# A change to a kernel

A Trainium2 kernel in raw Bass. Each change is traced through the code before it is run; then its result is given, and at the end why.

## The inputs

From the reference program:

~~~python
D_MODEL = 1024
BATCH = 1
SEQ = 512
DEPTH = 2
GRID_W = 64
CTX_LEN = 256
N_MIXERS = 4
MIX_CONV = 0
MIX_POOL = 1
MIX_MLA = 2
MIX_CHUNK = 3
BRANCH = D_MODEL
EPS = 1e-6
CONV_WIDTH = 31
POOL_WINDOWS = (2, 4, 8, 16)
POOL_GROUP = BRANCH // len(POOL_WINDOWS)
MLA_HEADS = D_MODEL // 128
MLA_NOPE = 128
MLA_ROPE = 64
MLA_V = 128
MLA_Q_RANK = 3 * D_MODEL // 8
MLA_KV_RANK = D_MODEL // 4
MLA_KVC = MLA_KV_RANK + MLA_ROPE
MLA_SCALE = (MLA_NOPE + MLA_ROPE) ** -0.5
ROPE_THETA = 10000.0
Q_BLOCK = 128
CHUNK = 128
CHUNK_GROUPS = 8
CHUNK_GC = BRANCH // CHUNK_GROUPS
N_MIXERS_2 = 2
FOURIER_GROUPS = 4
FOURIER_GROUP_DIM = D_MODEL // FOURIER_GROUPS
RET_HEADS = 4
RET_QK_DIM = D_MODEL // RET_HEADS
RET_V_DIM = 2 * RET_QK_DIM
RET_CHUNK = 128
ROPE_BASE = 10000.0
D_FF = -(-8 * D_MODEL // (3 * 256)) * 256
_drawn_inputs = setup_inputs
def setup_inputs(seed=0):
    out = dict(first_inputs(seed))
    for name, value in second_inputs(seed + 1).items():
        if name != "x":
            out[name + "_2"] = value
    return out
def setup_inputs(seed=0):
    import zlib
    import numpy as np
    out = dict(_drawn_inputs(seed))
    spreads = {}
    factors = {'norm_g': 3.66,
     'b_mod': 6.531,
     'cv_db': 8.0,
     'cv_ln_g': 8.0,
     'cv_ln_b': 24.666,
     'pl_scale': 6.11,
     'b_ada_2': 3.622,
     'norm_mix_g_2': 56.96,
     'norm_ffn_g_2': 7.585,
     'final_norm_g_2': 7.746,
     'b_ada_final_2': 4.284}
    for name, (base, spread) in spreads.items():
        noise = np.random.default_rng([zlib.crc32(name.encode()), seed]).standard_normal(out[name].shape)
        drawn = base * np.exp(spread * noise) if base else spread * noise
        out[name] = jnp.asarray(drawn.astype(out[name].dtype))
    for name, factor in factors.items():
        out[name] = (out[name] * factor).astype(out[name].dtype)
    return out
~~~

## The kernel

This version passes the check below. Parts that the changes do not touch are left out, as marked.

~~~python
from contextlib import ExitStack
import numpy as np
import concourse.bass as bass
from concourse import mybir
F32 = mybir.dt.float32
F32R = mybir.dt.float32r
ALU = mybir.AluOpType
ACT = mybir.ActivationFunctionType
P = 128
T = 512
D = 1024
DC = D // P
EPS = 1e-6
TAPS = 31
HALO = TAPS // 2
ROW = T + 2 * HALO
WINDOWS = (2, 4, 8, 16)
PAD = WINDOWS[-1] // 2
GROUPS = 4
GD = D // GROUPS
HEADS = 4
DK = D // HEADS
DV = 2 * DK
FF = -(-8 * D // (3 * 256)) * 256
FC = FF // P
PARTS = (8, 8, FC - 16)
SLOTS = 4
UNIT = 1024
MOD_COLS = 20 * DC
MOD_GROUPS = MOD_COLS // 4
MOD_1 = 12
V_C = 0
V_BIAS = V_C + 2 * DC
V_GAIN = V_BIAS + MOD_COLS
V_DW = V_GAIN + 7 * DC
V_DB = V_DW + TAPS * DC
V_LNG = V_DB + DC
V_LNB = V_LNG + DC
# ... lines 39 to 45 stand in the diff
G_START = 4
FIRST_PLACES = 10
BY_VECTOR = 2
def due(j, first):
    upto = lambda j: 0 if j < first else min(j + 1, 2 * (j - first + 1))
    return range(upto(j - 1), upto(j))
def sums_before(m):
    return max(m - 1, 1)
def starts(parts):
    at, found = 0, {}
    for name, n in parts:
        found[name] = at
        at += n
    return found, at
def head_order(of):
    out = []
    for h in range(HEADS):
        out += [of("qk", h), of("v", h), of("sc", h)]
        if 0 < h < HEADS - 1:
            out.append(of("ro", h - 1))
        out += [of("g", h), of("av", h)]
    return out + [of("ro", HEADS - 2), of("ro", HEADS - 1)]
# ... lines 68 to 83 left out
Z0, _ = starts(
# ... lines 85 to 87 left out
ZH = Z0["q2"] - Z0["q1"]
# ... lines 89 to 103 left out
H0 = {n: DC * i for i, n in enumerate((0, 1, 3, 4, 5, 6))}
TW = T // 2 + 2
TAPS_FIRST = TAPS + 1 + 4 * TAPS
TAPS_LEFT = TAPS_FIRST + 2 * (TAPS - PE_TAPS)
def build_program(nc, t):
    with ExitStack() as ctx:
        sem = lambda name: ctx.enter_context(nc.semaphore(name))
        sb = lambda name, shape, dt=F32: ctx.enter_context(nc.sbuf_tensor(name, shape, dt))
        w_raw = sb("w_raw", [P, SLOTS, UNIT])
        w_hi = sb("w_hi", [P, SLOTS, UNIT], F32R)
        w_lo = sb("w_lo", [P, SLOTS, UNIT], F32R)
        x = sb("x", [P, DC, T])
        h_hi = sb("h_hi", [P, DC, T], F32R)
        h_lo = sb("h_lo", [P, DC, T], F32R)
        f_hi = sb("f_hi", [P, 8, T], F32R)
        sq = sb("sq", [P, T])
        ssum = sb("ssum", [P, T])
        diag = sb("diag", [P, T])
        rb = sb("rb", [P, T])
        ident = sb("ident", [P, P])
        ones = sb("ones", [P, P])
        vec = sb("vec", [P, V_COLS])
        c_1 = sb("c_1", [P, DC])
        c_2 = sb("c_2", [P, DC])
        mraw = sb("mraw", [P, MOD_COLS])
        mtmp = sb("mtmp", [P, SLOTS])
# ... lines 130 to 135 stand in the diff
        sign = sb("sign", [P, 2])
        sh = sb("sh", [P, DC, 2], F32R)
        sh_raw = sb("sh_raw", [P, 4 * GROUPS])
        sh_sum = sb("sh_sum", [P, 2 * GROUPS])
        def phase(*parts, above=8 * T):
            with ExitStack() as s:
                if above:
# ... lines 143 to 149 stand in the diff
            ("cv_acc", [P, DC, T], F32), ("cv_g", [P, DC, T], F32))
        _, m_buf, z_buf, s_buf, pl_v, pl_s, pl_cnt, pl_g = phase(
            ("under_pl", [P, SLOTS * UNIT], F32),
            ("m_buf", [P, 2, T], F32), ("z_buf", [P, 2, T], F32), ("s_buf", [P, 2, T], F32),
            ("pl_v", [P, 2, T + 2 * PAD], F32), ("pl_s", [P, 2, T + 2 * PAD], F32),
            ("pl_cnt", [P, len(WINDOWS), T], F32), ("pl_g", [P, DC, T], F32))
        first_place = lambda n: (
            mods_ring[:, n, :] if n < SLOTS else
            cv_acc[:].rearrange("p (s c) n -> p s (c n)", s=SLOTS)[:, n - SLOTS, :] if n < 2 * SLOTS else
            cv_y[:, (n - 2 * SLOTS + 2) * UNIT:(n - 2 * SLOTS + 3) * UNIT] if n < FIRST_PLACES else
            first_place(n - FIRST_PLACES))
        c_diag = m_buf[:].rearrange("p a n -> p (a n)")
        fr_raw = s_buf[:, 1, :].rearrange("p (k n) -> p k n", k=2)
        _, _, fr_hi, fr_lo, ab_hi, ab_lo = phase(
            ("under_fr", [P, SLOTS * UNIT], F32), ("beside_fr", [P, 6 * T], F32),
            ("fr_hi", [P, 2, GD], F32R), ("fr_lo", [P, 2, GD], F32R),
            ("ab_hi", [P, 4, D], F32R), ("ab_lo", [P, 4, D], F32R))
        yh, sg, _, rot, mask, qk_hi, qk_lo, v_hi, v_lo = phase(
            ("yh", [P, 4, T], F32), ("sg", [P, 4, T], F32), ("beside_ret", [P, 4 * T], F32),
            ("rot", [P, 2, T], F32), ("mask", [P, T + 3 * P], F32),
            ("qk_hi", [P, 4, T], F32R), ("qk_lo", [P, 4, T], F32R),
# ... lines 171 to 173 left out
        ps = lambda name: ctx.enter_context(nc.psum_tensor(name, [P, T], F32))
        bank = [ps(f"bank{b}") for b in range(SLOTS)]
        ps_stat, ps_bc = ps("ps_stat"), ps("ps_bc")
        fr_bank = bank + [ps_bc, ps_stat] + bank[2:]
        c_all = ctx.enter_context(nc.psum_tensor("c_all", [P, 2 * T], F32))
        raw_in = [sem(f"raw_in{s}") for s in range(SLOTS)]
        mods_in = [sem(f"mods_in{s}") for s in range(SLOTS)]
        first_in = [sem(f"first_in{n}") for n in range(FIRST_PLACES)]
        x_in = [sem(f"x_in{b}") for b in range(4)]
        vec_in, cnt_in, fr_in, rot_in, mask_in, y_out = (
            sem(n) for n in ("vec_in", "cnt_in", "fr_in", "rot_in", "mask_in", "y_out"))
        hi_done = sem("hi_done")
        lo_done = sem("lo_done")
        unit_used = sem("unit_used")
        tile_done = sem("tile_done")
        left = [sem(f"left_bank{b}") for b in range(SLOTS)]
        zeroed, const_ready, c_ready = sem("zeroed"), sem("const_ready"), sem("c_ready")
        msum_step, msum_copied = sem("msum_step"), sem("msum_copied")
        c_diag_ready, c_all_done = sem("c_diag_ready"), sem("c_all_done")
        first_sum, first_mod, x_sum = sem("first_sum"), sem("first_mod"), sem("x_sum")
        rb_ready, xr_ready = sem("rb_ready"), sem("xr_ready")
        mod_step = sem("mod_step")
# ... lines 196 to 202 stand in the diff
            sem(n) for n in ("stat_done", "std_ready", "rstd_ready", "bc_done", "mean_done", "centered", "scaled"))
        m_ready, hh_ready, hl_ready = sem("m_ready"), sem("hh_ready"), sem("hl_ready")
        z_ready, zh_ready, zl_ready = sem("z_ready"), sem("zh_ready"), sem("zl_ready")
        halo_ready, y_ready, tap_done, ln_silu = sem("halo_ready"), sem("y_ready"), sem("tap_done"), sem("ln_silu")
        win_step, fr_const, fr_const_lo, ab_ready, vh_ready, rot_step = (
            sem(n) for n in ("win_step", "fr_const", "fr_const_lo", "ab_ready", "vh_ready", "rot_step"))
        out_ready = sem("out_ready")
        aff_ready, xa_hi, xa_lo, xa_used = sem("aff_ready"), sem("xa_hi"), sem("xa_lo"), sem("xa_used")
        sh_hi, sh_lo, sh_done, sh_copied, sh_ready = (
            sem(n) for n in ("sh_hi", "sh_lo", "sh_done", "sh_copied", "sh_ready"))
        def wait_unit(eng, name, n, i=0, per=SLOTS):
            eng.wait_ge(unit_used, per * i + (U0[name] + n + 1))
        def wait_left(eng, name, n, i=0, per=SLOTS):
            eng.wait_ge(left[n % SLOTS], (per // SLOTS) * i + ((R0[name] + n) // SLOTS + 1))
        def at(buf, i):
            return buf[:, i, :] if isinstance(i, int) else buf[:, bass.ds(i, 1), :].rearrange("p a n -> p (a n)")
        block = ctx.enter_context(nc.Block())
        @block.sync
        def _(sp):
            def four(name, a, first, width=UNIT, i=0, per_u=SLOTS, per_a=SLOTS, fresh=False):
                for s in range(SLOTS):
                    if not fresh:
                        sp.wait_ge(lo_done, per_u * i + (U0[name] + s + 1 - SLOTS))
                    src = a[bass.ds(per_a * i + (first + s), 1)].rearrange("a p n -> p (a n)")
                    sp.dma_start(w_raw[:, s, 0:width], src).then_inc(raw_in[s], 16)
            def later(name, n):
                U0[f"{name}+{n}"] = U0[name] + SLOTS * n
                return f"{name}+{n}"
            def mods(g, i=0, per=1):
                for s in range(SLOTS):
                    if isinstance(g, int) and g == G_START:
                        sp.wait_ge(first_sum, FIRST_PLACES + s + 1)
                    else:
                        sp.wait_ge(msum_step, SLOTS * per * i + (SLOTS * (g - 1 - G_START) + s + 1))
                    src = t["w_mods"][bass.ds(SLOTS * per * i + (SLOTS * g + s), 1)].rearrange("a p n -> p (a n)")
                    sp.dma_start(mods_ring[:, s, :], src).then_inc(mods_in[s], 16)
            def first_blocks(a, b):
                for n in range(a, b):
                    if n >= FIRST_PLACES:
                        sp.wait_ge(first_sum, n - FIRST_PLACES + 1)
                    sp.dma_start(first_place(n), t["w_mods"][n]).then_inc(first_in[n % FIRST_PLACES], 16)
            sp.dma_start(vec[:], t["vectors"]).then_inc(vec_in, 16)
            for b in range(4):
                sp.dma_start(x[:, 2 * b:2 * b + 2, :], t["x_t"][:, 2 * b:2 * b + 2, :]).then_inc(x_in[b], 16)
            first_blocks(0, 2 * BY_VECTOR)
            four("cv_ab", t["cv_ab"], 0, fresh=True)
            first_blocks(2 * BY_VECTOR, 2 * DC)
            mods(4)
# ... lines 251 to 256 stand in the diff
            four(later("cv_out", 0), t["cv_out"], 0)
            mods(6)
            four(later("cv_out", 1), t["cv_out"], SLOTS)
            mods(7)
            mods(8)
            mods(9)
            four(later("pl_v", 0), t["pl_v"], 0)
            sp.wait_ge(zl_ready, Z0["cv"] + DC)
            sp.dma_start(pl_cnt[:], t["pl_cnt"]).then_inc(cnt_in, 16)
            sp.dma_start(fr_raw, t["dft_feature"]).then_inc(fr_in, 16)
            four(later("pl_v", 1), t["pl_v"], SLOTS)
            mods(10)
            mods(11)
            four(later("pl_g", 0), t["pl_g"], 0)
            mods(12)
            four(later("pl_g", 1), t["pl_g"], SLOTS)
            mods(13)
            mods(14)
            mods(15)
            four("pl_grp", t["pl_grp"], 0, width=2 * GD)
            four(later("pl_out", 0), t["pl_out"], 0)
# ... lines 278 to 289 left out
            def ffn(layer, g):
                first_in = 0
                for p, n in enumerate(PARTS):
                    with sp.Fori(0, n // 2) as i:
# ... lines 294 to 300 left out
                    with sp.Fori(0, 2) as i:
# ... lines 302 to 309 left out
            def mask_load(h):
                sp.dma_start(mask[:], t["decay"][bass.ds(h, 1)].rearrange("a p n -> p (a n)")).then_inc(mask_in, 16)
            sp.wait_ge(zl_ready, Z0["f02"] + PARTS[2])
            sp.dma_start(rot[:], t["rotary"]).then_inc(rot_in, 16)
# ... lines 314 to 318 left out
            sp.wait_ge(zl_ready, Z0["p0"] + 4)
            mask_load(1)
            four("v1", t["ret"], 20)
            with sp.Fori(0, HEADS - 2) as h:
# ... lines 323 to 325 left out
                sp.wait_ge(zl_ready, ZH * h + (Z0["p1"] + 4))
# ... lines 327 to 332 left out
            for c in range(DC):
                sp.wait_ge(out_ready, c + 1)
                sp.dma_start(t["y_t"][:, c, :], x[:, c, :]).then_inc(y_out, 16)
            sp.wait_ge(y_out, 16 * DC)
        @block.gpsimd
        def _(pool):
# ... lines 339 to 347 left out
            def lo_part(u, s):
                pool.wait_ge(hi_done, u + 1)
                pool.tensor_tensor(w_lo[:, s, :], w_raw[:, s, :], w_hi[:, s, :].bitcast(F32),
# ... lines 351 to 356 left out
            pool.wait_ge(hl_ready, DC)
            rows = cv_y[:].rearrange("p (c n) -> p c n", c=DC)
            pool.memset(rows[:, :, 0:HALO], 0.0)
            pool.memset(rows[:, :, HALO + T:ROW], 0.0).then_inc(halo_ready, 1)
            def y_and_lo_parts(i, k):
                for q in range(2):
# ... lines 363 to 367 left out
                    at_y = (2 * i + q) * ROW + HALO
                    pool.tensor_tensor(cv_y[:, at_y:at_y + T], cv_g[:, 2 * q, :], cv_g[:, 2 * q + 1, :],
# ... lines 370 to 374 left out
            def tap(k):
                product = (sq, diag)[(k - 1) % 2]
                if k < ACT_TAPS:
                    pool.wait_ge(pool_tap, k)
                    pool.tensor_scalar(product[:], cv_y[:, ROW + k:ROW + k + T],
# ... lines 380 to 387 left out
            pool.tensor_scalar(cv_acc[:, 1, :], cv_y[:, ROW:ROW + T], vec[:, V_DW + 1:V_DW + 2],
# ... lines 389 to 412 left out
        def _(act):
            def refill(name, s, i=0, per=SLOTS):
# ... lines 415 to 419 left out
                act.activation(w_hi[:, u % SLOTS, :], w_raw[:, u % SLOTS, :], ACT.Copy).then_inc(hi_done, 1)
# ... lines 421 to 432 left out
            def norm(n):
                for c in range(DC):
                    act.wait_ge(m_ready, H0[n] + c + 1)
                    act.activation(h_hi[:, c, :], m_buf[:, c % 2, :], ACT.Identity,
                                   bias=mod[:, SHIFT[n] + c:SHIFT[n] + c + 1]).then_inc(hh_ready, 1)
            def hi(dst, q):
                act.activation(dst, z_buf[:, q, :], ACT.Copy).then_inc(zh_ready, 1)
            def shift_hi(n, scale):
                act.activation(sh[:, :, 0], mod[:, SHIFT[n]:SHIFT[n] + DC], ACT.Copy, scale=scale).then_inc(sh_hi, 1)
            def scaled_hi(dst, n, chunks):
                for c in chunks:
# ... lines 444 to 471 left out
            def first_hi(u):
                act.wait_ge(raw_in[u], 16)
                act.activation(w_hi[:, u, :], w_raw[:, u, :], ACT.Copy).then_inc(hi_done, 1)
            def first_h(c):
                bias = mod[:, c:c + 1]
                if c < BY_VECTOR:
                    act.wait_ge(m_ready, c + 1)
                    act.activation(h_hi[:, c, :], m_buf[:, c % 2, :], ACT.Identity, bias=bias).then_inc(hh_ready, 1)
# ... lines 480 to 483 left out
                act.wait_ge(hl_ready, max(c - 1, 1))
                act.activation(m[:], cv_g[:, c, :], ACT.Identity, bias=bias, scale=aff[:, c:c + 1]).then_inc(m_ready, 1)
                act.wait_ge(m_ready, c + 1)
                act.activation(h_hi[:, c, :], m[:], ACT.Copy).then_inc(hh_ready, 1)
# ... lines 488 to 498 left out
            def ab(i):
                for q in range(2):
# ... lines 501 to 503 left out
                    act.activation(cv_g[:, 2 * q, :], bank[2 * q][:], ACT.Copy).then_inc(left[2 * q], 1)
                    refill("cv_ab", 2 * q, i)
                    wait_unit(act, "cv_ab", 2 * q + 1, i)
                    act.activation(cv_g[:, 2 * q + 1, :], bank[2 * q + 1][:], ACT.Sigmoid).then_inc(left[2 * q + 1], 1)
# ... lines 508 to 512 left out
            def products(k, n):
                for m in range(k, k + n):
# ... lines 515 to 517 left out
                    act.activation((sq, diag)[(m - 1) % 2][:], cv_y[:, ROW + m:ROW + m + T], ACT.Copy,
                                   scale=vec[:, V_DW + DC * m + 1:V_DW + DC * m + 2]).then_inc(product_ready, 1)
            def gate_tile(j):
                wait_unit(act, "cv_g", j)
                act.activation(cv_g[:, j, :], bank[j % SLOTS][:], ACT.Silu).then_inc(left[j % SLOTS], 1)
# ... lines 523 to 553 left out
            for j in range(DC):
# ... lines 555 to 559 left out
                act.activation(pl_v[:, j % 2, PAD:PAD + T], bank[j % SLOTS][:], ACT.Copy).then_inc(left[j % SLOTS], 1)
# ... lines 561 to 563 left out
            for j in range(DC):
                wait_unit(act, "pl_g", j)
                act.activation(pl_g[:, j, :], bank[j % SLOTS][:], ACT.Silu).then_inc(left[j % SLOTS], 1)
# ... lines 567 to 586 left out
            for k in range(GROUPS):
# ... lines 588 to 593 left out
                u = bank[3 * k % SLOTS]
# ... lines 595 to 602 left out
                n = bank[(3 * k + 1) % SLOTS]
# ... lines 604 to 614 left out
            def ffn(layer, stat):
                for p, n in enumerate(PARTS):
                    name = f"in{layer}{p}"
                    with act.Fori(0, n // 2) as i:
                        for q in range(2):
                            wait_unit(act, name, 2 * q, i)
                            act.wait_ge(left[2 * q + 1], i + R0[name] // SLOTS)
                            act.activation(s_buf[:, q, :], bank[2 * q][:], ACT.Silu).then_inc(left[2 * q], 1)
# ... lines 623 to 631 left out
            def v_and_scores(h, n, first_refill):
                for s in range(first_refill if n else 3, 3):
                    refill(f"v{n}", s, h, UH)
                for j in range(4):
# ... lines 636 to 641 left out
                    act.activation(v_hi[:, j, :], bank[j][:], ACT.Copy).then_inc(vh_ready, 1)
# ... lines 643 to 646 left out
            def gate_silu(name, s, h=0):
                wait_unit(act, name, s, h, UH)
                act.activation(sg[:, s, :], bank[s][:], ACT.Silu).then_inc(left[s], 1)
                refill(name, s, h, UH)
            def copy_result(h, n):
                for j in range(4):
                    act.wait_ge(tile_done, 8 * h + (TD_HEAD + 8 * n + 4 + j + 1))
                    act.activation(yh[:, j, :], bank[j][:], ACT.Copy).then_inc(left[j], 1)
# ... lines 655 to 714 left out
            for c in range(DC):
                act.wait_ge(m_ready, H0[6] + c + 1)
# ... lines 717 to 719 left out
        def _(v):
# ... lines 721 to 750 left out
            def scaled_lo(dst_hi, dst_lo, stat, chunks):
                for c in chunks:
# ... lines 753 to 758 left out
            def norm(n, stat, lo=True):
# ... lines 760 to 764 left out
                for c in range(DC + 1):
                    if c < DC:
                        if c >= 2:
                            v.wait_ge(hl_ready if lo else out_ready, (H0[n] if lo else 0) + c - 1)
                        v.scalar_tensor_tensor(m_buf[:, c % 2, :], x[:, c, :], aff[:, c:c + 1], ps_bc[:],
                                               ALU.mult, ALU.mult).then_inc(m_ready, 1)
                    if c and lo:
                        v.wait_ge(hh_ready, H0[n] + c)
                        v.scalar_tensor_tensor(h_lo[:, c - 1, :], m_buf[:, (c - 1) % 2, :],
                                               mod[:, SHIFT[n] + c - 1:SHIFT[n] + c],
                                               h_hi[:, c - 1, :].bitcast(F32), ALU.add,
                                               ALU.subtract).then_inc(hl_ready, 1)
# ... lines 777 to 795 left out
            def z_free(z, i=0, per=0):
                if not isinstance(i, int) or per * i + z >= 2:
                    v.wait_ge(zl_ready, per * i + (z - 1))
            def lo(dst, hi, z, q, i=0, per=0):
                v.wait_ge(zh_ready, per * i + (z + 1))
                v.tensor_tensor(dst, z_buf[:, q, :], hi, ALU.subtract).then_inc(zl_ready, 1)
            def out(name, n, stat, per_unit=1, g=None, upto=2, ahead=None, first=0, shift=None):
                for j in range(DC):
# ... lines 804 to 808 left out
                    v.scalar_tensor_tensor(x[:, j, :], bank[j % SLOTS][:], gate(n, j), x[:, j, :],
# ... lines 810 to 834 left out
            def first_lo(c):
                v.wait_ge(hh_ready, c + 1)
                h = h_hi[:, c, :].bitcast(F32)
                if c < BY_VECTOR:
                    v.scalar_tensor_tensor(h_lo[:, c, :], m_buf[:, c % 2, :], mod[:, c:c + 1], h, ALU.add,
                                           ALU.subtract).then_inc(hl_ready, 1)
                else:
                    v.tensor_tensor(h_lo[:, c, :], (ps_stat, ps_bc)[c % 2][:], h, ALU.subtract).then_inc(hl_ready, 1)
# ... lines 843 to 870 left out
            def first_tap(q, c, k, bias=True):
                y, weight = cv_y[:, c * ROW + k:c * ROW + k + T], vec[:, V_DW + DC * k + c:V_DW + DC * k + c + 1]
# ... lines 873 to 877 left out
            def later_tap(q, c, k, out=None):
                if isinstance(k, int):
                    y, weight = cv_y[:, c * ROW + k:c * ROW + k + T], vec[:, V_DW + DC * k + c:V_DW + DC * k + c + 1]
                else:
                    y, weight = cv_y[:, bass.ds(k + c * ROW, T)], vec[:, bass.ds(DC * k + (V_DW + c), 1)]
# ... lines 883 to 897 left out
            for chunks in DVE_CHUNKS[1:]:
                first = PE_TAPS if chunks == DVE_CHUNKS[-1] else 0
                last = TAPS - 1
                v.wait_ge(y_ready, chunks[-1] + 1)
                for q, c in enumerate(chunks):
                    v.wait_ge(tap_done, done + (q - 1 if done > TAPS + 1 else 0))
                    first_tap(q, c, first)
                with v.Fori(first + 1, last) as k:
                    for q, c in enumerate(chunks):
                        v.wait_ge(tap_done, 2 * k + (done + q + 1 - 2 * (first + 1)))
                        later_tap(q, c, k)
                for q, c in enumerate(chunks):
# ... lines 910 to 913 left out
            v.wait_ge(pe_taps, 1)
            for q, c in enumerate(DVE_CHUNKS[-1]):
                v.wait_ge(tap_done, done + q - 1)
                v.tensor_tensor(cv_acc[:, c, :], bank[q][:], cv_acc[:, c, :], ALU.add).then_inc(tap_done, 1)
# ... lines 918 to 920 left out
            for c in range(DC + 1):
                if c < DC:
                    v.scalar_tensor_tensor(cv_acc[:, c, :], bank[2][:], -1.0 / D, cv_acc[:, c, :],
# ... lines 924 to 933 left out
            for c in range(DC + 2):
                if c < DC:
                    v.tensor_tensor(cv_acc[:, c, :], cv_acc[:, c, :], ps_bc[:], ALU.mult).then_inc(scaled, 1)
                if 1 <= c <= DC:
                    n = c - 1
                    v.wait_ge(ln_silu, n + 1)
                    z_free(Z0["cv"] + n)
                    v.tensor_tensor(z_buf[:, n % 2, :], cv_acc[:, n, :], cv_g[:, n, :], ALU.mult).then_inc(z_ready, 1)
                if c >= 2:
                    n = c - 2
                    lo(f_lo[:, n, :], f_hi[:, n, :].bitcast(F32), Z0["cv"] + n, n % 2)
# ... lines 945 to 954 left out
            v.wait_ge(hh_ready, 2 * DC)
            v.wait_ge(hl_ready, 2 * DC)
            c_diagonal(lambda k: c_2[:, k:k + 1])
            v.wait_ge(cnt_in, 16)
            for j in range(DC):
# ... lines 960 to 971 left out
                z_free(Z0["pv"] + j)
# ... lines 973 to 978 left out
                lo(f_lo[:, j, :], f_hi[:, j, :].bitcast(F32), Z0["pv"] + j, j % 2)
# ... lines 980 to 983 left out
            for j in range(DC + 1):
                if j < DC:
                    wait_unit(v, "pl_grp", j // 2)
                    wait_left(v, "pl_g", j)
                    z_free(Z0["pg"] + j)
                    v.scalar_tensor_tensor(z_buf[:, j % 2, :], bank[j % SLOTS][:], vec[:, V_POOL + j:V_POOL + j + 1],
                                           pl_g[:, j, :], ALU.mult, ALU.mult).then_inc(left[j % SLOTS], 1)
                if j:
                    n = j - 1
                    lo(h_lo[:, n, :], h_hi[:, n, :].bitcast(F32), Z0["pg"] + n, n % 2)
# ... lines 994 to 1008 left out
            def both_halves(q, sine):
                half, back = slice(0, T // 2 + 1), slice(1, T // 2)
# ... lines 1011 to 1015 left out
            for n in range(8):
                part = slice((n // 4) * T, (n // 4 + 1) * T)
# ... lines 1018 to 1021 left out
            for k in range(GROUPS):
                v.wait_ge(tile_done, 8 + 3 * k + 3)
                wait_left(v, "fr_2", 3 * k)
                for q in range(2):
                    z_free(Z0["fr"] + 2 * k + q)
                    done = (z_ready, left[(3 * k + 2) % SLOTS])[q]
                    both_halves(q, bank[(3 * k + 2) % SLOTS]).then_inc(done, 1)
                for q in range(2):
                    lo(f_lo[:, 2 * k + q, :], f_hi[:, 2 * k + q, :].bitcast(F32), Z0["fr"] + 2 * k + q, q)
# ... lines 1031 to 1034 left out
            def ffn(layer, n, stat, g=None):
                for p, chunks in enumerate(PARTS):
                    name, z0 = f"in{layer}{p}", Z0[f"f{layer}{p}"]
                    with v.Fori(0, chunks // 2) as i:
                        if g is not None:
                            sum_mods(g, i)
                        for q in range(2):
# ... lines 1042 to 1044 left out
                            v.tensor_tensor(z_buf[:, q, :], bank[2 * q + 1][:], s_buf[:, q, :],
                                            ALU.mult).then_inc(left[2 * q + 1], 1)
                            lo(at(f_lo, 2 * i + q), at(f_hi, 2 * i + q).bitcast(F32), z0 + q, q, i, 2)
                    if g is not None:
                        g += chunks // 2
# ... lines 1050 to 1059 left out
            def rotary(half, h, n):
                b0, b1 = bank[2 * half], bank[2 * half + 1]
                z0 = Z0["qk0"] + 2 * half if n == 0 else Z0[f"{'qk'[half]}{n}"]
# ... lines 1063 to 1086 left out
            def head_rest(h, n):
                for j in range(4):
                    v.wait_ge(vh_ready, 4 * h + (4 * n + j + 1))
                    v.tensor_tensor(v_lo[:, j, :], bank[j][:], v_hi[:, j, :].bitcast(F32),
                                    ALU.subtract).then_inc(left[j], 1)
                v.wait_ge(mask_in, 16 * h + 16 * (n + 1))
                for j in range(5):
                    if j < 4:
                        v.wait_ge(tile_done, 8 * h + (TD_HEAD + 8 * n + j + 1))
                        z_free(Z0[f"p{n}"] + j, h, ZH)
                        v.tensor_tensor(z_buf[:, j % 2, :], bank[j][:], mask[:, (3 - j) * P:(3 - j) * P + T],
                                        ALU.mult).then_inc(left[j], 1)
                    if j:
                        m = j - 1
                        lo(f_lo[:, 4 + m, :], f_hi[:, 4 + m, :].bitcast(F32), Z0[f"p{n}"] + m, m % 2, h, ZH)
            def head_add(h, n, tiles=range(DC)):
                for j in tiles:
                    wait_unit(v, f"ro{n}", j // 2, h, UH)
                    v.scalar_tensor_tensor(x[:, j, :], bank[j % SLOTS][:], gate(4, j), x[:, j, :],
# ... lines 1106 to 1127 left out
            def head_result(h, n, y_hi, y_lo):
                z0 = Z0[f"y{n}"]
# ... lines 1130 to 1168 left out
            out(f"ro{h}", 4, "n5", per_unit=2)
            norm(5, ST["n5"])
            ffn(1, 5, "n6")
            norm(6, ST["n6"], lo=False)
        @block.tensor
        def _(pe):
            def three(out, w_h, w_l, m_h, m_l, start, stop):
                pe.matmul(out, w_h, m_h, start=start, stop=False)
                pe.matmul(out, w_h, m_l, start=False, stop=False)
                return pe.matmul(out, w_l, m_h, start=False, stop=stop)
            def bank_ready(name, n, i=0, per=SLOTS):
                before = (R0[name] + n) // SLOTS
                if not isinstance(i, int) or before:
                    pe.wait_ge(left[n % SLOTS], (per // SLOTS) * i + before)
            def unit_ready(name, n, i=0, per=SLOTS):
                pe.wait_ge(lo_done, per * i + (U0[name] + n + 1))
            def tile(s, k, a_hi, a_lo, chunks, offset=0):
                w = slice((offset + k) * P, (offset + k + 1) * P)
                return three(bank[s][:], w_hi[:, s, w], w_lo[:, s, w], a_hi[:, k, :], a_lo[:, k, :],
                             k == 0, k == chunks - 1)
            def four_tiles(name, first, a_hi, a_lo, chunks=DC, i=0, ready=None, together=SLOTS, upto=None):
# ... lines 1190 to 1214 stand in the diff
            def columns(src, start, stop):
                for j in range(4):
                    last = pe.matmul(ps_stat[:, j:j + 1], src[:, j * P:(j + 1) * P], ones[:, 0:1],
                                     start=start and j == 0, stop=stop and j == 3)
                return last
            def stat(name, i=0, per=0):
                if name in AHEAD or name[0] == "h":
                    pe.wait_ge(sum_step, per * i + (SS0[name] + (4 if name[0] == "h" else DC)))
                    columns(ssum, True, True).then_inc(stat_done, 1)
                    return
                pe.wait_ge(sum_step, SS0[name] + DC - 1)
                columns(ssum, True, False)
                pe.wait_ge(sq_ready, SQ0[name] + DC)
                columns(sq, False, True).then_inc(stat_done, 1)
                keep_busy(BUSY["std"], ps_bc)
            def spread(s):
                pe.wait_ge(rstd_ready, s + 1)
                for j in range(4):
                    last = pe.matmul(ps_bc[:, j * P:(j + 1) * P], rstd[:, j:j + 1].to_broadcast([P, P]), ident[:],
                                     start=True, stop=True)
                last.then_inc(bc_done, 1)
            def mean(n):
                pe.wait_ge(sum_step, n)
                pe.matmul(ps_bc[:], ones[:], ssum[:], start=True, stop=True).then_inc(mean_done, 1)
            def out(name, a_hi, a_lo, ready, together=SLOTS):
                four_tiles(name, 0, a_hi, a_lo, ready=ready, together=together)
                four_tiles(name, SLOTS, a_hi, a_lo)
            def spread_c(n):
                for k in range(DC):
                    pe.wait_ge(c_diag_ready, DC * n + k + 1)
                    last = pe.matmul(c_all[:, k * P:(k + 1) * P], ones[:], c_diag[:, k * P:(k + 1) * P],
                                     start=True, stop=True)
                last.then_inc(c_all_done, 1)
            pe.wait_ge(const_ready, 1)
            spread_c(0)
            pe.wait_ge(x_sum, DC - 1)
            columns(ssum, True, True).then_inc(stat_done, 1)
            pe.wait_ge(vec_in, 16)
            keep_busy(BUSY["std"], bank[0])
            spread(ST["n0"])
            keep_busy(BUSY["first norm"], bank[0])
            four_tiles("cv_ab", 0, h_hi, h_lo, ready=h_part(0), upto=DC - 2)
            with pe.Fori(1, 4) as i:
# ... lines 1258 to 1268 stand in the diff
            pe.wait_ge(tap_done, TAPS_FIRST)
            for c in (0, 2, 3, 4, 5, 1, 6, 7):
                if c == 1:
                    pe.wait_ge(pool_tap, TAPS)
                if c >= 6:
                    pe.wait_ge(tap_done, TAPS_LEFT + c - 5)
                last = pe.matmul(bank[2][:], ones[:], cv_acc[:, c, :], start=c == 0, stop=c == DC - 1)
            last.then_inc(mean_done, 1)
            def pair_columns(c):
                pe.wait_ge(pair_sum, c + 1)
                columns(diag, c == 0, c == DC // 2 - 1).then_inc(stat_done if c == DC // 2 - 1 else sq_used, 1)
            between = {5: lambda: pair_columns(0), 8: lambda: pair_columns(1), 11: lambda: pair_columns(2),
                       14: lambda: pair_columns(3), 19: lambda: spread(ST["cv"])}
            for s in range(SLOTS):
                unit_ready("cv_g", SLOTS + s)
                bank_ready("cv_g", SLOTS + s)
                if s == 2:
                    pe.wait_ge(centered, DC)
                for k in range(DC):
                    last = tile(s, k, h_hi, h_lo, DC)
                    if k == DC - 1:
# ... lines 1290 to 1292 left out
            out("cv_out", f_hi, f_lo, z_part("cv"), together=2)
# ... lines 1294 to 1296 left out
            for name in ("pl_v", "pl_g"):
                for b in range(2):
                    four_tiles(name, SLOTS * b, h_hi, h_lo, ready=h_part(1) if (name, b) == ("pl_v", 0) else None)
# ... lines 1300 to 1302 left out
            for k in range(GROUPS):
                unit_ready("pl_grp", k)
                for d in range(2):
                    bank_ready("pl_grp", 2 * k + d)
                    for c in range(2):
                        w = slice(c * GD + d * P, c * GD + (d + 1) * P)
                        pe.wait_ge(zl_ready, Z0["pv"] + 2 * k + c + 1)
                        last = three(bank[(2 * k + d) % SLOTS][:], w_hi[:, k, w], w_lo[:, k, w],
                                     f_hi[:, 2 * k + c, :], f_lo[:, 2 * k + c, :], c == 0, c == 1)
                last.then_inc(unit_used, 1)
            out("pl_out", h_hi, h_lo, z_part("pg"), together=2)
            pe.wait_ge(fr_const_lo, 1)
            pe.wait_ge(sh_lo, SH[2])
            for cols, at_ in ((slice(0, P), ps_bc[:, 0:2 * GROUPS]), (slice(P, P + 1), ps_bc[0:1, 2 * GROUPS:4 * GROUPS])):
# ... lines 1317 to 1322 left out
            for k in range(DC):
                pe.wait_ge(xa_lo, XA0["n2"] + k + 1)
                gg, c = k % 4 // 2, k % 2
                for tok in range(4):
# ... lines 1327 to 1333 left out
                    cols = slice(tok * P, (tok + 1) * P)
# ... lines 1335 to 1342 left out
            for k in range(GROUPS):
# ... lines 1344 to 1346 left out
                for part in range(3):
                    n = 3 * k + part
                    bank_ready("fr_2", n)
                    rows = bank[n % SLOTS][0:1, 0:TW] if part == 1 else bank[n % SLOTS][:, 0:TW]
                    c = k * GD + (0, P, P)[part]
                    cols = slice(c, c + 1) if part == 1 else slice(c, c + P)
                    for s in range(4):
                        slot, at_ = (2 if part == 2 else 0) + s // 2, slice((s % 2) * TW, (s % 2 + 1) * TW)
# ... lines 1355 to 1357 left out
            out("fr_out", f_hi, f_lo, z_part("fr"), together=2)
# ... lines 1359 to 1361 left out
            def ffn(layer, n):
                for p, chunks in enumerate(PARTS):
                    name = f"in{layer}{p}"
                    if p == 0:
                        four_tiles(name, 0, h_hi, h_lo, ready=h_part(n))
                    with pe.Fori(1 if p == 0 else 0, chunks // 2) as i:
                        four_tiles(name, 0, h_hi, h_lo, i=i)
                    four_tiles(f"out{layer}{p}", 0, f_hi, f_lo, chunks, ready=z_part(f"f{layer}{p}"),
                               together=2)
                    four_tiles(f"out{layer}{p}", SLOTS, f_hi, f_lo, chunks)
# ... lines 1372 to 1383 left out
            def v_units(h, n, units):
                for u in units:
                    unit_ready(f"v{n}", u, h, UH)
                    for tok in range(4):
                        if u == 0:
                            bank_ready(f"v{n}", tok, h, RH)
                        for kk in range(2):
                            k, cols = 2 * u + kk, slice(tok * P, (tok + 1) * P)
                            last = three(bank[tok][:], h_hi[:, k, cols], h_lo[:, k, cols],
                                         w_hi[:, u, kk * DV:(kk + 1) * DV], w_lo[:, u, kk * DV:(kk + 1) * DV],
# ... lines 1394 to 1397 left out
            def first_v():
                for toks, units in (((0, 1), (0, 1)), ((0, 1), (2, 3)), ((2,), range(SLOTS)), ((3,), range(SLOTS))):
                    for tok in toks:
                        if units[0] == 0:
                            bank_ready("v0", tok)
                        for u in units:
                            if tok == 0:
                                unit_ready("v0", u)
                            for k in (2 * u, 2 * u + 1):
                                cols, w = slice(tok * P, (tok + 1) * P), slice(k % 2 * DV, (k % 2 + 1) * DV)
                                last = three(bank[tok][:], h_hi[:, k, cols], h_lo[:, k, cols], w_hi[:, u, w],
                                             w_lo[:, u, w], k == 0, k == DC - 1)
# ... lines 1410 to 1413 left out
            def scores(h, n):
                z = Z0["qk0"] + 4 if n == 0 else Z0[f"k{n}"] + 2
                pe.wait_ge(zl_ready, ZH * h + z)
                for j in range(4):
                    bank_ready(f"sc{n}", j, h, RH)
                    cols = slice(j * P, (j + 1) * P)
                    for c in range(2):
                        last = three(bank[j][:], qk_hi[:, 2 + c, cols], qk_lo[:, 2 + c, cols],
                                     qk_hi[:, c, :], qk_lo[:, c, :], c == 0, c == 1)
                    last.then_inc(tile_done, 1)
            def project_unit(h, n, u, y_hi, y_lo, tiles=(0, 1)):
                unit_ready(f"ro{n}", u, h, UH)
                for d in tiles:
                    bank_ready(f"ro{n}", 2 * u + d, h, RH)
                    for k in range(4):
                        w = slice((4 * d + k) * P, (4 * d + k + 1) * P)
                        last = three(bank[(2 * u + d) % SLOTS][:], w_hi[:, u, w], w_lo[:, u, w], y_hi[:, k, :],
# ... lines 1431 to 1433 left out
            def project(h, n, y_hi, y_lo):
                def share(u, d, k):
                    w = slice((4 * d + k) * P, (4 * d + k + 1) * P)
                    return three(bank[(2 * u + d) % SLOTS][:], w_hi[:, u, w], w_lo[:, u, w], y_hi[:, k, :],
                                 y_lo[:, k, :], k == 0, k == 3)
                for k in range(4):
                    pe.wait_ge(zl_ready, ZH * h + (Z0[f"y{n}"] + k + 1))
# ... lines 1441 to 1458 left out
            def result(h, n):
                pe.wait_ge(zl_ready, ZH * h + (Z0[f"p{n}"] + 4))
                for j in range(4):
                    bank_ready(f"av{n}", j, h, RH)
                    cols = slice(j * P, (j + 1) * P)
                    for s in range(4):
                        last = three(bank[j][:], v_hi[:, s, cols], v_lo[:, s, cols], f_hi[:, 4 + s, :],
                                     f_lo[:, 4 + s, :], s == 0, s == 3)
                    last.then_inc(tile_done, 1)
            four_tiles("qk0", 0, h_hi, h_lo, ready=h_part(4))
# ... lines 1469 to 1497 left out
            for u in range(SLOTS):
                if u == 0:
                    unit_ready(f"ro{h}", 0)
                    for k in range(4):
                        pe.wait_ge(zl_ready, Z0[f"y{h}"] + k + 1)
                        for d in range(2):
                            if k == 0:
                                bank_ready(f"ro{h}", d)
                            w = slice((4 * d + k) * P, (4 * d + k + 1) * P)
                            last = three(bank[d][:], w_hi[:, 0, w], w_lo[:, 0, w], v_hi[:, k, :], v_lo[:, k, :],
# ... lines 1508 to 1518 left out
def tiles_of(w):
    k, n = w.shape
    return w.reshape(k // P, P, n // P, P).transpose(2, 1, 0, 3).reshape(n // P, P, k)
def columns(v):
    return v.reshape(-1, P).T
def layout(a):
    out = {}
    out["x_t"] = a["x"][0].T.reshape(DC, P, T).transpose(1, 0, 2)
    gains = [a["norm_g"][0], a["norm_g"][1], a["norm_mix_g_2"][0], a["norm_ffn_g_2"][0],
             a["norm_mix_g_2"][1], a["norm_ffn_g_2"][1], a["final_norm_g_2"]]
    biases = [a["b_mod"].reshape(-1), a["b_ada_2"].reshape(-1), a["b_ada_final_2"]]
    out["vectors"] = np.concatenate(
        [columns(v) for v in [a["c"][0], a["c_2"][0], *biases, *gains, a["cv_dw"][0].reshape(-1), a["cv_db"][0],
                              a["cv_ln_g"][0], a["cv_ln_b"][0], a["pl_scale"][0]]], axis=1)
    mods = [w for w in (*a["w_mod"], *a["w_ada_2"], a["w_ada_final_2"])]
    w = np.concatenate(mods, axis=1).T.reshape(-1, P, D)
    first = w[:2 * DC].reshape(2, DC, P, D).transpose(1, 0, 2, 3).reshape(-1, P, D)
    out["w_mods"] = np.concatenate([first, w[2 * DC:]])
    cv = tiles_of(a["cv_w_in"][0])
    out["cv_ab"] = cv[:2 * DC].reshape(2, DC, P, D).transpose(1, 0, 2, 3).reshape(2 * DC, P, D)
    out["cv_g"] = cv[2 * DC:]
    taps = a["cv_dw"][0][:PE_TAPS].reshape(PE_TAPS, DC, P)
# ... lines 1541 to 1547 stand in the diff
    out["pl_grp"] = a["pl_w_grp"][0].reshape(GROUPS, 2, P, GD).transpose(0, 2, 1, 3).reshape(GROUPS, P, 2 * GD)
    out["pl_out"] = tiles_of(a["pl_w_out"][0])
    order = np.concatenate([np.r_[g * GD:g * GD + P, g * GD + P, g * GD + GD - 1:g * GD + P:-1]
                            for g in range(GROUPS)])
    out["fr_out"] = tiles_of(a["w_fourier_out_2"][0][order])
    for layer in range(2):
        gate_up = tiles_of(a["w_ffn_in_2"][layer])
        out[f"ff_in{layer}"] = gate_up.reshape(2, FC, P, D).transpose(1, 0, 2, 3).reshape(2 * FC, P, D)
        w = a["w_ffn_out_2"][layer]
        out[f"ff_out{layer}"] = np.concatenate([tiles_of(w[:8 * P]), tiles_of(w[8 * P:16 * P])])
        out[f"ff_tail{layer}"] = tiles_of(w[16 * P:])
    w_in, w_out = a["w_ret_in_2"][0], a["w_ret_out_2"][0]
    ret = []
    for h in range(HEADS):
        q, k = (tiles_of(w_in[:, o + h * DK:o + (h + 1) * DK]) for o in (0, HEADS * DK))
        v = w_in[:, 2 * HEADS * DK + h * DV:2 * HEADS * DK + (h + 1) * DV]
        v = v.reshape(4, 2, P, DV).transpose(0, 2, 1, 3).reshape(4, P, 2 * DV)
        g0 = 2 * HEADS * DK + HEADS * DV + h * DV
        o = tiles_of(w_out[h * DV:(h + 1) * DV])
        ret += [q, k, v, tiles_of(w_in[:, g0:g0 + DV]),
                o.reshape(4, 2, P, DV).transpose(0, 2, 1, 3).reshape(4, P, 2 * DV)]
    out["ret"] = np.concatenate(ret)
    return out
def tables():
# ... lines 1572 to 1576 left out
    out["dft_feature"] = (feature * ortho).reshape(2, P, GD).transpose(1, 0, 2)
    s, tt = np.arange(T)[:, None], np.arange(TW)[None, :]
    both = np.concatenate([np.cos(angle(s, tt, T)), np.sin(angle(s, tt, T))])
    out["dft_token"] = both.reshape(4, 2, P, TW).transpose(0, 2, 1, 3).reshape(4, P, 2 * TW)
# ... lines 1581 to 1593 left out
def kernel(**inputs):
# ... lines 1595 to 1603 left out
    return np.ascontiguousarray(y.transpose(1, 0, 2).reshape(D, T).T[None])
~~~

## The check

Each version is built for the chip and then run in the instruction-level simulator with its race detector on. The run must end, and the outputs must be finite and agree with the reference within bounds. A version can fail by a data race, a semaphore race, a deadlock, NaN or inf, wrong values, a read of memory that it has not written, or a refusal by the build. The simulator fills memory that was never written with NaN and refuses most reads of bytes that still belong to an earlier tile. The race detector takes semaphore waits and drains, with what follows from them, as order. Queue order serves between TensorE's matmuls and transposes, except in the row-tile case below; on another engine it does not order a compute instruction's write after an earlier compute instruction's read, whatever the distance. It also counts as data races, when nothing orders them, two engines on one PSUM bank and 32-partition quadrant, reads included; two matmuls from different row tiles of one tiling mode into one bank and quadrant; and two Pool instructions in which different Q7 cores both read or both write the same 16 partitions, the cores being counted from each operand's start partition. A wait on an engine's compute instruction covers its earlier compute instructions. Most reads of SBUF or PSUM bytes last written under another tensor's name are refused, padding included.

## Change 1, to the kernel above

~~~diff
--- before.py
+++ after.py
@@ -39,7 +39,8 @@
 V_POOL = V_LNB + DC
 V_COLS = V_POOL + DC
 DVE_CHUNKS = ((0,), (2, 3), (4, 5), (6, 7))
-PE_TAPS = 16
+PE_TAPS = 18
+TAPS_APART = 16
 ACT_TAPS = 13
 BUSY = {"std": 1, "norm": 2, "conv": 6, "squares": 3, "layer norm": 4, "first norm": 4}
 SHIFT = [3 * DC * n for n in range(7)]
@@ -130,6 +131,7 @@
         mod = sb("mod", [P, MOD_COLS])
         aff = sb("aff", [P, DC])
         stdev = sb("stdev", [P, 4])
+        dg_rest = sb("dg_rest", [P, 2, (PE_TAPS - TAPS_APART) * P])
         rstd = sb("rstd", [P, 4])
         eps = sb("eps", [P, 1])
         spare = sb("spare", [P, 1])
@@ -143,7 +145,7 @@
                     s.enter_context(nc.sbuf_tensor(f"above_{parts[0][0]}", [P, above], F32))
                 return [s.enter_context(nc.sbuf_tensor(n, shape, dt)) for n, shape, dt in parts]
         f_lo, = phase(("f_lo", [P, 8, T], F32R), above=0)
-        cv_dg, = phase(("cv_dg", [P, 2, PE_TAPS, P], F32), above=0)
+        cv_dg, = phase(("cv_dg", [P, 2, TAPS_APART, P], F32), above=0)
         mods_ring, = phase(("mods_ring", [P, SLOTS, UNIT], F32))
         _, cv_y, cv_acc, cv_g = phase(
             ("under_cv", [P, SLOTS * UNIT], F32), ("cv_y", [P, DC * ROW], F32),
@@ -196,7 +198,7 @@
         sq_ready, sum_step, sq_used = sem("sq_ready"), sem("sum_step"), sem("sq_used")
         pair_sum = sem("pair_sum")
         pool_tap = sem("pool_tap")
-        dg_in, pe_taps = sem("dg_in"), sem("pe_taps")
+        dg_in, dg_rest_in, pe_taps = sem("dg_in"), sem("dg_rest_in"), sem("pe_taps")
         product_ready = sem("product_ready")
         v_done = sem("v_done")
         stat_done, std_ready, rstd_ready, bc_done, mean_done, centered, scaled = (
@@ -251,6 +253,7 @@
             with sp.Fori(1, 4) as i:
                 four("cv_ab", t["cv_ab"], 0, i=i)
             sp.dma_start(cv_dg[:], t["cv_dg"]).then_inc(dg_in, 16)
+            sp.dma_start(dg_rest[:], t["cv_dg_rest"]).then_inc(dg_rest_in, 16)
             mods(5)
             for b in range(2):
                 four(later("cv_g", b), t["cv_g"], SLOTS * b)
@@ -1190,25 +1193,31 @@
                 done = (upto or chunks // 2) if ready else 0
                 for s0 in range(0, SLOTS, together):
                     for k in range(done):
-                        ready(k)
+                        w = slice(k * P, (k + 1) * P)
+                        ready[0](k)
                         for s in range(s0, s0 + together):
                             if k == 0:
                                 unit_ready(name, first + s, i)
                                 bank_ready(name, first + s, i)
-                            tile(s, k, a_hi, a_lo, chunks)
+                            pe.matmul(bank[s][:], w_hi[:, s, w], a_hi[:, k, :], start=k == 0, stop=False)
+                            pe.matmul(bank[s][:], w_lo[:, s, w], a_hi[:, k, :], start=False, stop=False)
+                        ready[1](k)
+                        for s in range(s0, s0 + together):
+                            pe.matmul(bank[s][:], w_hi[:, s, w], a_lo[:, k, :], start=False, stop=k == chunks - 1)
                 for s in range(SLOTS):
                     if not ready:
                         unit_ready(name, first + s, i)
                         bank_ready(name, first + s, i)
                     for k in range(done, chunks):
                         if ready and s == 0:
-                            ready(k)
+                            ready[0](k)
+                            ready[1](k)
                         last = tile(s, k, a_hi, a_lo, chunks)
                     last.then_inc(unit_used, 1)
             def h_part(n):
-                return lambda k: pe.wait_ge(hl_ready, H0[n] + k + 1)
+                return (lambda k: pe.wait_ge(hh_ready, H0[n] + k + 1)), (lambda k: pe.wait_ge(hl_ready, H0[n] + k + 1))
             def z_part(name):
-                return lambda k: pe.wait_ge(zl_ready, Z0[name] + k + 1)
+                return (lambda k: pe.wait_ge(zh_ready, Z0[name] + k + 1)), (lambda k: pe.wait_ge(zl_ready, Z0[name] + k + 1))
             def keep_busy(n, out):
                 for _ in range(n):
                     pe.matmul(out[:], ones[:], vec[:, 0:T], start=True, stop=True)
@@ -1258,11 +1267,14 @@
                 four_tiles("cv_ab", 0, h_hi, h_lo, i=i)
             four_tiles("cv_g", 0, h_hi, h_lo)
             pe.wait_ge(dg_in, 16)
+            pe.wait_ge(dg_rest_in, 16)
             for q, c in enumerate(DVE_CHUNKS[-1]):
                 pe.wait_ge(y_ready, c + 1)
                 bank_ready("cv_g", SLOTS + q)
                 for k in range(PE_TAPS):
-                    last = pe.matmul(bank[q][:], cv_dg[:, q, k, :], cv_y[:, c * ROW + k:c * ROW + k + T],
+                    w = (cv_dg[:, q, k, :] if k < TAPS_APART else
+                         dg_rest[:, q, (k - TAPS_APART) * P:(k - TAPS_APART + 1) * P])
+                    last = pe.matmul(bank[q][:], w, cv_y[:, c * ROW + k:c * ROW + k + T],
                                      start=k == 0, stop=k == PE_TAPS - 1)
             last.then_inc(pe_taps, 1)
             bank_ready("cv_g", SLOTS + 2)
@@ -1541,7 +1553,8 @@
     dg = np.zeros((P, 2, PE_TAPS, P), np.float32)
     for q, c in enumerate(DVE_CHUNKS[-1]):
         dg[np.arange(P), q, :, np.arange(P)] = taps[:, c].T
-    out["cv_dg"] = dg
+    out["cv_dg"] = dg[:, :, :TAPS_APART]
+    out["cv_dg_rest"] = dg[:, :, TAPS_APART:].reshape(P, 2, -1)
     out["cv_out"] = tiles_of(a["cv_w_out"][0])
     pl = tiles_of(a["pl_w_in"][0])
     out["pl_v"], out["pl_g"] = pl[:DC], pl[DC:]
~~~

### Trace

**Step 1. Inventory in diff order.**
- Constants: `PE_TAPS` 16→18, `TAPS_APART = 16`; `TAPS_LEFT` and the Vector tap range follow.
- SBUF: `dg_rest` [P, 2, 256] F32 is new; `cv_dg` is now shaped by `TAPS_APART`.
- Semaphore `dg_rest_in` is new.
- Sync queue: one more DMA into `dg_rest`.
- `four_tiles`: for each k, the two products on `a_hi` follow `ready[0]`, and the product on `a_lo` follows `ready[1]`. Banks 0 to 3, `w_hi`, `w_lo`.
- `h_part` and `z_part` return pairs: `hh_ready`/`hl_ready` and `zh_ready`/`zl_ready`.
- Conv matmuls: a wait on `dg_rest_in`, and weights from `dg_rest` for k = 16, 17.
- `layout`: `cv_dg` is cut and `cv_dg_rest` is added.

**Step 2. Does SBUF still hold everything?**
Fixed part, bytes per partition:
- Seven 16384-byte buffers (`w_raw`, `w_hi`, `w_lo`, `x`, `h_hi`, `h_lo`, `f_hi`): 114688.
- `sq`, `ssum`, `diag`, `rb`: 8192. `ident`, `ones`: 1024.
- `vec`: V_COLS = 16+160+56+248+8+8+8+8 = 512 columns, 2048.
- Small ones: 64 (`c_1`, `c_2`) + 640 + 16 + 640 + 32 + 16 + 16 + 4 + 4 + 8 + 64 + 64 + 32 = 1600.

The sum is 127552, or 129600 with `dg_rest` (2·256·4 = 2048).

Phases, each including the 16384 above:
- Conv: 16384+16384+8·542·4 (17344)+16384+16384 = 82880.
- Pool: 16384+16384+12288+4224+4224+8192+16384 = 78080.
- Fourier: 16384+16384+12288+4096+32768 = 81920.
- Retention: 16384+24576+4096+3584, plus `qk` at 16384, plus `v_hi` and `v_lo`, whose shapes are left out. Their use as four chunks of 512 gives 16384, so 81408.

The peak is 129600 + 82880 = 212480. The Trainium skill's SBUF page gives 224 KiB less 16 KiB of descriptor scratch, which is 212992. That leaves a few hundred bytes. Rounding each small tensor up to 32 bytes costs 128; rounding to 64 costs 448. The first fits, so the margin is thin but positive. Lines 171 to 173 are partly unseen and remain a small risk.

**Step 3. Does `cv_dg` touch its neighbour?**
It takes 2·16·128·4 = 16384 bytes with `above=0`. `mods_ring` starts after `above=8*T` floats, also 16384 bytes. The two meet exactly, so `mods(5)` loads nothing over taps. `dg_rest` has a name and bytes of its own, in no phase.

**Step 4. Who fills `dg_rest`, and is the fill waited for?**
`sp.dma_start(dg_rest[:], t["cv_dg_rest"]).then_inc(dg_rest_in, 16)` is the only writer and the only increment. `pe.wait_ge(dg_rest_in, 16)` precedes the conv matmuls. Each DMA has its own semaphore, so no mixed count of sixteen can satisfy either wait.
The host array is `dg[:, :, 16:]`, shape (128, 2, 2, 128), reshaped to (128, 2, 256), which equals the tile. `cv_dg` gets (128, 2, 16, 128), also equal. How `t` is declared is left out (lines 1595 to 1603).

**Step 5. Conv operands and tap coverage.**
For k = 15 the weight is `cv_dg[:, q, 15, :]`. For k = 16 it is `dg_rest[:, q, 0:128]`, and for k = 17 `dg_rest[:, q, 128:256]`, which hold `taps[16]` and `taps[17]`. Every operand is F32 in SBUF, 128×128 against 128×512, into one bank. Start falls on k = 0 and stop on k = 17.
On Vector, `first = PE_TAPS` is 18: `first_tap` at 18, `Fori(19, 30)` takes 19 to 29, and tap 30 ends the chunk. That is 13 taps per chunk, 0 to 17 and 18 to 30 without gap or overlap.

**Step 6. Do the tap counts agree?**
`TAPS_FIRST` = 31+1+124 = 156. `TAPS_LEFT` = 156 + 2·13 = 182. Loop wait: k = 19, q = 0 gives 38 + done + 1 − 38 = done+1; k = 24 gives done+11; k = 29, q = 1 gives done+22. Two first taps and eleven trips of two make 24, and the last pair makes 26. The two adds of `bank[q]` bring 183 and 184, which are what Tensor awaits for c = 6 and 7. The update of `done` is in left-out lines 910 to 913.

**Step 7. The reordered matmuls in `four_tiles`.**
At k = 0, s = 0 the `w_hi·a_hi` product has start, then `w_lo·a_hi`, then s = 1 and so on, each in its own bank. The `w_hi·a_lo` products follow without start. Does a start wipe a neighbour's partial sum? The clear covers one bank, and each s owns one, so no.
With `upto=6`, k = 0..5 run split, and k = 6, 7 go through `tile`, whose final product carries stop. For 8 chunks done is 4; for the 6-chunk part done is 3, and `tile` does 3..5. In every case three products per k reach the bank, and `last` is bound by `tile` before `unit_used`. No `lo·lo` term existed before either.

**Step 8. Does `hh_ready` guarantee `h_hi[:, k]`?**
The ACT lines `h_hi[:, c, :] ... .then_inc(hh_ready, 1)` run in chunk order. For layer 0, k = 0 needs 1 and k = 5 needs 6. For layer 1, H0 = 8, so k = 0 needs 9. Vector's `v.wait_ge(hh_ready, H0[n] + c)` uses the same numbering before reading chunk c−1. The increment sits on the writing instruction itself, so the data is complete. `h_lo` is read only after `hl_ready`.

**Step 9. Does `zh_ready` guarantee the a_hi of each caller?**
`lo` waits `zh_ready, per*i + (z + 1)` and then reads the matching hi: `f_hi` for cv and fr, `h_hi` for pg, `f_hi` at 2i+q for the ffn parts. The new wait is `Z0[name] + k + 1` on the same numbering. For "cv", k = 3 needs Z0+4, the fourth hi. In the ffn, trip i = 1, q = 1 is z0+3, matching k = 3.

**Step 10. Was an old `hl` or `zl` wait silently ordering something else?**
Bank reads by ACT or Vector are released through `left`, and `bank_ready` still precedes the first matmul of each bank. Weights are covered by `unit_ready`, where `lo_done` follows `hi_done`. In the first norm, ACT and Vector work on `ps_stat` and `ps_bc`, while Tensor uses banks 0 to 3, so no bank is shared. Vector reads `ps_bc` during later norms, yet nothing in `four_tiles` writes it. By the end of a call every k has passed `ready[1]`, so the ordering that follows, such as `spread`, is as strong as before.

**Step 11. Could the new waits form a cycle?**
Tensor now holds for hi, then unit and bank, then lo. The lo parts need hi plus Vector, and no unit of this same call. The earlier version needed the same set before its first product. No wait is added that Tensor itself must satisfy later.

**Step 12. Weighing.**
No fault is found. The riskiest new access is Tensor's read of `f_hi` and `h_hi` before the lo part exists, closed by `pe.wait_ge(zh_ready, Z0[name] + k + 1)` and its `hh_ready` twin. Next comes the thin SBUF margin, which the sum closes. Other callers of `h_part` or `z_part` in left-out lines cannot be judged. The forecast is that the build should fit and the check should pass.

Verdict before the run: it passes the check (chance of passing: 84 in 100).

### Result

The version passed the check. It also gave the right result on a Trainium2 chip.

## Why change 1 passed

A near version failed with a data race:

~~~text
RaceCondition: Single-core race (core 0)
WRITE(cv_dg) without proper synchronization with prior op WRITE(mods_ring) which is DVE instruction #75, but this WRITE is only synchronized with DVE instructions through #74. The current op is SDMA packets on HWDGE queue of SP (qSPDynamicHW) engines 0,1,2,3,4,5,6,7,8,9,10,11,12,13,14,15 (#41 on engine 0).
[cut]
~~~

From that version to this one (the hunks that bear on the fault; one other is left out):

~~~diff
--- before.py
+++ after.py
@@ -40,5 +40,6 @@
 V_COLS = V_POOL + DC
 DVE_CHUNKS = ((0,), (2, 3), (4, 5), (6, 7))
-PE_TAPS = 19
+PE_TAPS = 18
+TAPS_APART = 16
 ACT_TAPS = 13
 BUSY = {"std": 1, "norm": 2, "conv": 6, "squares": 3, "layer norm": 4, "first norm": 4}
@@ -131,4 +132,5 @@
         aff = sb("aff", [P, DC])
         stdev = sb("stdev", [P, 4])
+        dg_rest = sb("dg_rest", [P, 2, (PE_TAPS - TAPS_APART) * P])
         rstd = sb("rstd", [P, 4])
         eps = sb("eps", [P, 1])
@@ -144,5 +146,5 @@
                 return [s.enter_context(nc.sbuf_tensor(n, shape, dt)) for n, shape, dt in parts]
         f_lo, = phase(("f_lo", [P, 8, T], F32R), above=0)
-        cv_dg, = phase(("cv_dg", [P, 2, PE_TAPS, P], F32), above=0)
+        cv_dg, = phase(("cv_dg", [P, 2, TAPS_APART, P], F32), above=0)
         mods_ring, = phase(("mods_ring", [P, SLOTS, UNIT], F32))
         _, cv_y, cv_acc, cv_g = phase(
@@ -252,4 +254,5 @@
                 four("cv_ab", t["cv_ab"], 0, i=i)
             sp.dma_start(cv_dg[:], t["cv_dg"]).then_inc(dg_in, 16)
+            sp.dma_start(dg_rest[:], t["cv_dg_rest"]).then_inc(dg_rest_in, 16)
             mods(5)
             for b in range(2):
@@ -1265,9 +1268,12 @@
             four_tiles("cv_g", 0, h_hi, h_lo)
             pe.wait_ge(dg_in, 16)
+            pe.wait_ge(dg_rest_in, 16)
             for q, c in enumerate(DVE_CHUNKS[-1]):
                 pe.wait_ge(y_ready, c + 1)
                 bank_ready("cv_g", SLOTS + q)
                 for k in range(PE_TAPS):
-                    last = pe.matmul(bank[q][:], cv_dg[:, q, k, :], cv_y[:, c * ROW + k:c * ROW + k + T],
+                    w = (cv_dg[:, q, k, :] if k < TAPS_APART else
+                         dg_rest[:, q, (k - TAPS_APART) * P:(k - TAPS_APART + 1) * P])
+                    last = pe.matmul(bank[q][:], w, cv_y[:, c * ROW + k:c * ROW + k + T],
                                      start=k == 0, stop=k == PE_TAPS - 1)
             last.then_inc(pe_taps, 1)
@@ -1548,5 +1554,6 @@
     for q, c in enumerate(DVE_CHUNKS[-1]):
         dg[np.arange(P), q, :, np.arange(P)] = taps[:, c].T
-    out["cv_dg"] = dg
+    out["cv_dg"] = dg[:, :, :TAPS_APART]
+    out["cv_dg_rest"] = dg[:, :, TAPS_APART:].reshape(P, 2, -1)
     out["cv_out"] = tiles_of(a["cv_w_out"][0])
     pl = tiles_of(a["pl_w_in"][0])
~~~

The tightest place is the start of `mods_ring`. `cv_dg` begins at the bottom of the phase area (`above=0`), while `mods_ring` begins after 8·512·4 = 16384 bytes. With `cv_dg, = phase(("cv_dg", [P, 2, TAPS_APART, P], F32), above=0)` the tile is 2·16·128·4 = 16384 bytes and ends exactly there. Taps 16 and 17 go to `dg_rest`, with its own bytes, its own DMA and `pe.wait_ge(dg_rest_in, 16)`.

The near version used `PE_TAPS = 19` in one tile: 19456 bytes, 3072 of them inside slot 0 of `mods_ring`. The message names exactly that pair, WRITE(cv_dg) by the SP queue's DMA against WRITE(mods_ring) by DVE instruction #75, ordered only through #74. The write is likely Vector's work on the group loaded by `mods(4)`. The `msum_step` wait for that group stands in `mods(5)`, after the `cv_dg` DMA. With no shared bytes, no such wait is needed.

The rule comes from the code's layout and the message: where tensors placed over each other share bytes, a write and any other access to those bytes need an order between them, such as a semaphore wait.

The split matmuls hold too: each hi increment sits on the ACT write, and the lo product follows `ready[1](k)`.

The trace in hindsight. The forecast was right. Step 3 decided it: 16384 bytes against a start of 16384. It asked only whether `mods(5)` would load over the taps. The near version failed the other way, with the `cv_dg` load meeting an earlier Vector write in the ring; the same byte count closes both. It did not mention that `f_lo` shares those bytes, where Vector's `v.wait_ge(pe_taps, 1)` gives the order. The recounts of 212480 bytes and of taps 183 and 184 agree. Steps 2, 4, 6 and 9 leaned on left-out lines: the `v_hi` and `v_lo` shapes, the declaration of inputs, the update of `done`, and some hi writers. The pass settles that the space and those counts work.

To carry over. When a tensor placed over others by hand grows, compute its end in bytes against the start of every live neighbour, and look for a semaphore wait before the DMA that fills it, against earlier writes as well as later loads.
